# A change to a kernel

A Trainium2 kernel in Tile. Each change is traced through the code before it is run; then its result is given, and at the end why.

## The inputs

From the reference program:

~~~python
D_MODEL = 1024
BATCH = 1
SEQ = 256
DEPTH = 1
A_HEADS = 8
A_KV_HEADS = 2
A_HEAD_DIM = 64
IDX_HEADS = 8
IDX_DIM = 64
TOPK_MAX = 256
B_HEADS = 8
B_HEAD_DIM = 64
A_WIDTH = A_HEADS * A_HEAD_DIM
B_WIDTH = B_HEADS * B_HEAD_DIM
MIX_WIDTH = A_WIDTH + B_WIDTH
A_KV_WIDTH = A_KV_HEADS * A_HEAD_DIM
IDX_Q_WIDTH = IDX_HEADS * IDX_DIM
IN_SPLITS = (A_WIDTH, A_KV_WIDTH, A_KV_WIDTH, IDX_Q_WIDTH, IDX_DIM, IDX_HEADS,
             B_WIDTH, B_WIDTH, B_WIDTH, B_HEADS)
IN_COLS = sum(IN_SPLITS)
Q_BLOCK = 128
N_GROUPS = 4
EXPERTS_PER_GROUP = 8
N_EXPERTS = N_GROUPS * EXPERTS_PER_GROUP
TOPK_EXPERT = 2
D_FF_EXPERT = D_MODEL // 4
N_MOD = 6
EPS = 1e-6
HG_HEADS = 4
HG_KDIM = 128
HG_VDIM = 128
HG_WIDTH = HG_HEADS * HG_KDIM
CHUNK = 32
LRU_WIDTH = 512
LRU_BLOCKS = 8
LRU_BLOCK_DIM = LRU_WIDTH // LRU_BLOCKS
CONV_WIDTH = 4
LRU_C = 8.0
D_MIX = HG_WIDTH + LRU_WIDTH
D_IN = 4 * HG_WIDTH + 2 * LRU_WIDTH
D_FF = -(-8 * D_MODEL // (3 * 256)) * 256
def setup_inputs(seed=0):
    out = dict(first_inputs(seed))
    for name, value in second_inputs(seed + 1).items():
        if name != "x":
            out[name + "_2"] = value
    return out
def setup_inputs(seed=0):
    import zlib
    import numpy as np
    out = dict(_drawn_inputs(seed))
    spreads = {}
    factors = {'g_mix': 2.753,
     'g_out_a': 8.0,
     'g_out_b': 8.0,
     'g_ffn': 7.174,
     'b_group': 8.0,
     'b_router': 8.0,
     'g_final': 15.637,
     'mix_norm_w_2': 3.579,
     'hg_norm_w_2': 24.143,
     'lru_ba_2': 55.975,
     'lru_bx_2': 40.81,
     'ffn_norm_w_2': 13.013,
     'final_norm_w_2': 7.468,
     'conv_b_2': 5.985}
    for name, (base, spread) in spreads.items():
        noise = np.random.default_rng([zlib.crc32(name.encode()), seed]).standard_normal(out[name].shape)
        drawn = base * np.exp(spread * noise) if base else spread * noise
        out[name] = __import__('jax').numpy.asarray(drawn.astype(out[name].dtype))
    for name, factor in factors.items():
        out[name] = (out[name] * factor).astype(out[name].dtype)
    return out
~~~

## The kernel

This version passes the check below. Parts that the changes do not touch are left out, as marked.

~~~python
from contextlib import ExitStack
import concourse.bass as bass
import concourse.tile as tile
from concourse import mybir
from concourse._compat import with_exitstack
FT = mybir.dt.float32
FR = mybir.dt.float32r
BF = mybir.dt.bfloat16
I32 = mybir.dt.int32
AF = mybir.ActivationFunctionType
OP = mybir.AluOpType
AX = mybir.AxisListType
PSUM = bass.MemoryType.PSUM
T = 256
D = 1024
EPS = 1e-6
NEG = -(2.0 ** 100)
GONE = -3.0e38
# ... lines 19 to 30 stand in the diff
    pe, act, dve, pool = nc.tensor, nc.scalar, nc.vector, nc.gpsimd
    def dram(name, off, ap):
        a = A[name]
        return bass.AP(tensor=a.tensor, offset=a.offset + off, ap=ap)
    const = ctx.enter_context(tc.tile_pool(name="const", bufs=1))
    raw = ctx.enter_context(tc.tile_pool(name="raw", bufs=RAW1))
    ps = ctx.enter_context(tc.tile_pool(name="ps", bufs=8, space=PSUM))
    small = ctx.enter_context(tc.tile_pool(name="small", bufs=2))
    def bank(shape, name):
        return ps.tile(shape, FT, name=name, tag="bank")
    RAW = 2048
    trickle = []
    def load(name, shape, *src):
        n = 1
        for s in shape:
            n *= s
        t = raw.tile([128, RAW], FT, name=name, tag="raw")
        v = t[:, :n]
        if len(shape) == 2:
            v = v.rearrange("p (a b) -> p a b", a=shape[0])
        for i, s_ in enumerate(src):
            n = shape[0] // len(src)
            tc.keep_in_program_order(nc.sync.dma_start(v[:, n * i:n * i + n] if len(src) > 1 else v, s_))
        for _ in range(2):
            if trickle:
                dst, src_ = trickle.pop(0)
                tc.keep_in_program_order(nc.sync.dma_start(dst, src_))
# ... lines 58 to 62 left out
    def held(ins):
        if holding:
            tc.keep_in_program_order(ins)
# ... lines 66 to 68 left out
    def hilo(hi, lo, src, eng=dve):
        held(act.activation(hi, src, AF.Copy))
        held(eng.tensor_tensor(lo, src, f32(hi), op=OP.subtract))
    def split(src, name, n, eng=dve):
        hi = spl.tile([128, 1024], FR, name=name + "h", tag="hi")[:, :n]
        lo = spl.tile([128, 1024], FR, name=name + "l", tag="lo")[:, :n]
        hilo(hi, lo, src, eng)
        return hi, lo
    def held_pe(ins):
        if len(holding) > 1:
            tc.keep_in_program_order(ins)
    def mm(o, lhsT, rhs, start, stop):
        held_pe(pe.matmul(o, lhsT, rhs, start=start, stop=stop, skip_group_check=True))
    def warm(n):
        if n:
            p = bank([128, 128], "p_warm")
            for _ in range(n):
                tc.keep_in_program_order(
                    pe.matmul(p, ident, ones, start=True, stop=True, skip_group_check=True))
# ... lines 88 to 94 left out
    act.dma_start(bcol, dram("b_ada", 0, [[8, 128], [D, 6], [1, 8]]))
# ... lines 96 to 98 left out
    def ada_piece(v):
        w = wada.setdefault(v, [])
        q = len(w)
        w.append(load(f"wada{v}_{q}", (2, D), dram("w_ada", 2 * q * 6 * D + v * D,
                                                   [[8 * 6 * D, 128], [6 * D, 2], [1, D]])))
    WIN = 2896
    def win_load(c0, n):
        return [load_cols(f"win{c0}_{k}", "w_in", WIN, c0, n, 4 * k, 4) for k in range(2)]
    xt = const.tile([128, 2, D], FT, name="xt")
    modrow = const.tile([128, 2, D], FT, name="modrow")
# ... lines 109 to 111 left out
    raw2 = pr2.enter_context(tc.tile_pool(name="raw2", bufs=RING.count(2)))
# ... lines 113 to 115 left out
    a0 = p1.enter_context(tc.tile_pool(name="a0", bufs=1, side="right"))
# ... lines 117 to 125 left out
    for _ in range(4):
        ada_piece(0)
    tc.keep_in_program_order(nc.sync.dma_start(xt, dram("x", 0, [[D, 128], [128 * D, 2], [1, D]])))
    for _ in range(4):
        ada_piece(1)
    def small_load(dst, src):
        trickle.append((dst, src))
# ... lines 133 to 152 left out
    small_load(wst[:, 1:5], dram("w_router", 0, [[64, 128], [8 * D, 4], [1, 64]]))
# ... lines 154 to 156 left out
    for half in range(2):
        small_load(modrow[32 * half:32 * half + 1, 0, 0:512],
                          dram("b_ada", 2 * D + 512 * half, [[D, 1], [1, 512]]))
    small_load(modrow[0:1, 1], dram("b_ada", 5 * D, [[D, 1], [1, D]]))
# ... lines 161 to 169 left out
    for name in 'bq bq bk 2 2 bk bv bv 3 5 aq kv 2 2 3 3 aq 3 5 5 5 4 4 4 4'.split():
        if name == "kv":
            w_kv = load_cols("wkv", "w_in", WIN, 512, 256, 0, 8)
        elif name in COLS:
            c0, n = COLS[name]
            k = len(later[name])
            later[name].append(load_cols(f"win{c0}_{k}", "w_in", WIN, c0, n, 4 * k, 4))
        else:
            ada_piece(int(name))
    wo = []
    def wob_load():
        for i in range(2):
            wo.append(load(f"wob{i}", (2, D), dram("w_out", (512 + 256 * i) * D,
                                                  [[D, 128], [128 * D, 2], [1, D]])))
    ORDER = [[4 * q + c for c in range(4)] for q in range(NEXP // 4)]
    loads = [(e, k) for u in ORDER for k in "gud" for e in u]
    W, last = {}, []
    def load_experts(n):
        for _ in range(n):
            if not loads:
                return
            i = len(W)
# ... lines 192 to 198 stand in the diff
            if k == "d" and e in ORDER[-1]:
                last.append((v, name, e))
                if len(last) == 4:
                    for o, w in LAST:
                        for v_, n_, e_ in last:
                            tc.keep_in_program_order(
                                nc.sync.dma_start(v_[:, :, o:o + w],
                                                  dram(n_, e_ * D * 256 + o, [[2048, 128], [D, 2], [1, w]])))
            else:
                tc.keep_in_program_order(
                    nc.sync.dma_start(v, dram(name, e * D * 256, [[2048, 128], [shape[1], shape[0]], [1, shape[1]]])))
            W[e, k] = v
    def woa_load():
        for i in range(2):
            w = raw.tile([128, RAW], FT, name=f"woa{i}", tag="raw")
            v = w[:, :2048].rearrange("p (a b) -> p a b", a=2)
            for g in range(2):
                tc.keep_in_program_order(
                    nc.sync.dma_start(v[64 * g:64 * g + 64],
                                      dram("w_out", (g * 256 + 2 * i * 64) * D, [[D, 64], [64 * D, 2], [1, D]])))
            wo.append(v)
    ident = const.tile([128, 128], FT, name="ident")
    pool.memset(ident, 1.0)
    pool.affine_select(ident, ident, pattern=[[-1, 128]], base=0, channel_multiplier=1,
                       compare_op=OP.is_equal, fill=0.0)
    ident_b = const.tile([128, 128], BF, name="ident_b")
    dve.tensor_copy(ident_b, ident)
# ... lines 226 to 235 left out
    for o in range(2):
        dve.tensor_copy(dup[:, 64 * o:64 * o + 64], ident[:80, 0:64])
    maskb = a1.tile([128, 128], BF, name="maskb")
# ... lines 239 to 241 left out
    negsel = a1.tile([128, 8, 128], BF, name="negsel")
# ... lines 243 to 249 left out
    ali = a1.tile([128, 8, T], BF, name="ali")
# ... lines 251 to 254 left out
    trib = const.tile([128, 128], BF, name="trib")
# ... lines 256 to 258 left out
    oneb = const.tile([128, 128], BF, name="oneb")
# ... lines 260 to 267 left out
    cs = const.tile([128, 8], FT, name="cs")
    dve.tensor_mul(cs, sg, c8)
    csr = a1.tile([128, 8, 32], FT, name="csr")
    dve.tensor_copy(csr, cs[:, :, None].to_broadcast([128, 8, 32]))
    modcol = const.tile([128, 4, 8], FT, name="modcol")
    def ada(v):
# ... lines 274 to 286 left out
        if row:
            m = modrow[:, v // 3]
            dve.tensor_tensor(part, p, m[:, 0:512], op=OP.add)
            for half in range(2):
                p = bank([128, 512], "p_row")
                mm(p, selh[:, half, :], part, True, True)
                act.activation(m[:, 512 * half:512 * half + 512], p, AF.Copy)
        else:
            act.activation(part, p, AF.Copy)
# ... lines 296 to 301 left out
    def gate_row():
        m = modrow[:, 1]
        for q in range(4):
            for jj in range(2):
                w = wada[5][q][:, jj]
                act.activation(w, w, AF.Copy, scale=cs[:, 2 * q + jj:2 * q + jj + 1])
                pool.tensor_tensor(m, m, w, op=OP.add)
            yield
    def gate_row_end():
        m = modrow[:, 1]
        b = [bank([128, 512], "p_row") for _ in range(2)]
        for half in range(2):
            mm(b[half], ones, m[:, 512 * half:512 * half + 512], True, True)
        for half in range(2):
            act.activation(m[:, 512 * half:512 * half + 512], b[half], AF.Copy)
# ... lines 317 to 321 left out
    def rstd_of(ssq, n, name, post=None):
        t = small.tile(list(ssq.shape), FT, name=name + "s", tag="ns")
        held(act.activation(t, ssq, AF.Sqrt, bias=epsc[:, 0:1], scale=1.0 / n))
        r = post if post is not None else small.tile(list(ssq.shape), FT, name=name + "r", tag="nr")
        dve.reciprocal(r, t)
        return r
    def sumsq(src, name, junk):
        s = small.tile([128, 1], FT, name=name)
        act.activation(junk, src, AF.Square, accum_out=s)
        return s
    def transpose_block(src, banks, t):
        for j in range(8):
            pe.transpose(banks[j // 2][:, j % 2, t * 128:t * 128 + 128], src[:, j::8], ident)
    def transposes(src, by_column=False):
        out_ = [bank([128, 2, T], "p_tr") for _ in range(4)]
        if by_column:
            for j in range(8):
                for t in range(2):
                    pe.transpose(out_[j // 2][:, j % 2, t * 128:t * 128 + 128], src[:, t, j::8], ident)
        else:
            for t in range(2):
                transpose_block(src[:, t], out_, t)
        return out_
    def scaled(banks, scale, bias, hi, lo, keep):
        for j in range(8):
            p = banks[j // 2][:, j % 2]
            sc = scale[:, j:j + 1]
            if bias is None:
                act.activation(hi[:, j], p, AF.Copy, scale=sc)
                dve.scalar_tensor_tensor(lo[:, j], p, sc, f32(hi[:, j]), op0=OP.mult, op1=OP.subtract)
            else:
# ... lines 353 to 355 left out
                (dve if j % 2 else pool).tensor_tensor(lo[:, j], full, f32(hi[:, j]), op=OP.subtract)
    xn = prob1.rearrange("p (t a) b -> p t (a b)", t=2)
    g0, g1 = ada(0), ada(1)
    for _ in g0:
        pass
    for t in range(2):
        r = rstd_of(sumsq(xt[:, t], "ss", xn[:, t]), D, "rs")
        dve.tensor_scalar(xn[:, t], xt[:, t], r, None, op0=OP.mult)
    next(g1)
    xTb = [bank([128, 2, T], "p_tr") for _ in range(4)]
# ... lines 366 to 368 left out
    for _ in g1:
# ... lines 370 to 383 left out
    cumR = a1.tile([128, T], BF, name="cumR")
# ... lines 385 to 389 left out
    def proj_fm(w, dst, scale, perm=False):
        banks = []
        for jp in range(4):
            def cut(jp=jp):
                src = w[jp // 2][:, 2 * (jp % 2):2 * (jp % 2) + 2, :]
                if not perm:
                    return split(src.rearrange("p a b -> p (a b)"), "wi", 1024)
                hi = spl.tile([128, 1024], FR, name="wih", tag="hi")
                lo = spl.tile([128, 1024], FR, name="wil", tag="lo")
                for jj in range(2):
                    v = [x[:, jj * 512:jj * 512 + 512].rearrange("p (r g d) -> p r g d", r=4, g=2)
                         for x in (hi, lo)]
                    hilo(v[0], v[1], src[:, jj].rearrange("p (g r d) -> p r g d", g=2, r=4))
                return hi, lo
            def prod(hi, lo, jp=jp):
                if jp == 0:
                    banks.extend(bank([128, 2, T], "p_w") for _ in range(2))
# ... lines 407 to 412 left out
                if jp == 3:
                    for b in range(2):
                        act.activation(dst[:, 2 * b:2 * b + 2], banks[b], AF.Copy, scale=scale)
            yield cut, prod
    def proj_ik():
# ... lines 418 to 423 left out
        def prod(hi, lo):
# ... lines 425 to 427 left out
            act.activation(ikw, p, AF.Copy)
        yield cut, prod
    def proj_bv():
        pvb = []
        for jp in range(4):
# ... lines 433 to 435 left out
            def prod(hi, lo, jp=jp):
                if jp == 0:
                    pvb.extend(bank([128, 512], "p_bv") for _ in range(2))
# ... lines 439 to 444 left out
                if jp == 3:
                    for t in range(2):
                        act.activation(bv[:, t], pvb[t], AF.Copy)
            yield cut, prod
    def proj_kv():
        pk = []
        for jq in range(2):
            def cut(jq=jq):
                return split(w_kv[:, 4 * jq:4 * jq + 4, :].rearrange("p a b -> p (a b)"), "wkv", 1024)
            def prod(hi, lo, jq=jq):
# ... lines 455 to 461 left out
                if jq == 1:
                    act.activation(akv, pk[0], AF.Copy)
            yield cut, prod
    trb, add_outs = [], []
    def turn_x(t):
        b = [bank([128, 4, 128], "p_tr") for _ in range(2)]
        for j in range(8):
            held_pe(pe.transpose(b[j // 4][:, j % 4], xt[:, t, j::8], ident))
# ... lines 470 to 478 left out
    def proj_out(part_, oh, ol, rs):
        acc, kept = [], []
        for r in range(4):
            def cut(r=r):
                return split(wo[2 * part_ + r // 2][:, r % 2], "wo", 1024)
            def prod(hi, lo, r=r):
                if r == 0:
                    acc.extend([bank([128, 512], "p_wo") for _ in range(2)] for _ in range(2))
# ... lines 487 to 513 left out
    def forget():
        p = bank([128, T], "p_dup")
        mm(p, dup, ikw, True, True)
        act.activation(ikT, p, AF.Copy)
        p = bank([128, 2, 80], "p_iwt")
        for t in range(2):
            pe.transpose(p[:, t], ikw[:, t * 128:t * 128 + 128], ident[:80, :80])
# ... lines 521 to 530 left out
        dve.scalar_tensor_tensor(lf, z, 0.0, na, op0=OP.min, op1=OP.subtract)
        yield
        p = bank([8, T], "p_lft")
        for t in range(2):
            pe.transpose(p[:, t * 128:t * 128 + 128], lf[:, t], ident)
# ... lines 536 to 539 left out
        dve.tensor_tensor(rest, cum, cumR[0:8], op=OP.subtract)
        dve.tensor_copy(cumR[32:40], rest)
        dve.tensor_tensor(cumR[64:72], rest, cumR[32:40], op=OP.subtract)
        yield
        p = bank([128, 2, 8], "p_cq")
        for t in range(2):
            pe.transpose(p[:, t], cum[:, t * 128:t * 128 + 128], ident[:8, :8])
# ... lines 547 to 549 left out
    def indexer(t):
# ... lines 551 to 557 left out
        rl = prob1 if t else a0.tile([128, 8, n], FT, name="rl", tag="P0")
        banks = [bank([128, hpb, n], "p_dot") for _ in range(nb)]
# ... lines 560 to 584 left out
        sb = a1.tile([128, n], BF, name=f"selb{t}")
# ... lines 586 to 588 left out
    def attn(kind, t):
# ... lines 590 to 593 left out
        if kind == "a" and t == 0:
            p = bank([128, 2, 128], "p_av")
            for t_ in range(2):
                pe.transpose(p[:, t_], akv[:, 1, t_ * 128:t_ * 128 + 128], ident)
            dve.tensor_copy(av, p)
        banks = [bank([128, hpb, n], "p_sc") for _ in range(nb)]
        for k in range(4):
            for o in range(2):
# ... lines 602 to 604 left out
                if kind == "a":
                    mm(d, aqT[rs_, k, ts], akv[rs_, 0, 0:n], True, False)
                    mm(d, ident_b, ali[:, i, T - n:], False, False)
                    mm(d, ident_b, sel[t], False, True)
                else:
                    mm(d, bqT[rs_, k, ts], bkT[rs_, k, 0:n], True, False)
                    mm(d, negsel[:, 2 * k + o], cumR[:, 0:n], False, False)
                    mm(d[:, ts], ident_b, maskb, False, True)
        P = prob1 if t else a0.tile([128, 8, n], FT, name=kind + "P", tag="P0")
# ... lines 614 to 617 left out
        for i, b in enumerate(banks):
            s = slice(i * hpb, (i + 1) * hpb)
            dve.tensor_reduce(mx[:, s], b, axis=AX.X, op=OP.max)
            if kind == "a":
                dve.tensor_scalar(bias[:, s], mx[:, s], -1.0, None, op0=OP.mult)
            else:
                s_ = cumq[:, t].rearrange("p o k -> p (o k)")[:, s]
                dve.tensor_tensor(mx[:, s], mx[:, s], s_, op=OP.add)
                dve.tensor_tensor(bias[:, s], s_, mx[:, s], op=OP.subtract)
            for k in range(hpb):
                h = i * hpb + k
                act.activation(P[:, h], b[:, k], AF.Exp, bias=bias[:, h:h + 1], accum_out=sm[:, h:h + 1])
            if t == 0 or i % 2:
                yield
        for g in range(2):
            g4 = slice(4 * g, 4 * g + 4)
            dve.reciprocal(rc[:, g4], sm[:, g4])
            dve.tensor_tensor(P[:, g4], P[:, g4], rc[:, g4, None].to_broadcast([128, 4, n]), op=OP.mult)
            yield
        PT = a1.tile([128, t + 1, 8, 128], FT, name=kind + "PT", tag="PT", bufs=1)
        for g in range(2):
            for kb in range(t + 1):
                b = bank([128, 4, 128], "p_pt")
                for i in range(4):
                    pe.transpose(b[:, i], P[:, 4 * g + i, kb * 128:kb * 128 + 128], ident)
                if kb or g:
                    act.activation(PT[:, kb, 4 * g:4 * g + 4], b, AF.Copy)
# ... lines 645 to 679 left out
    def tick(n):
# ... lines 681 to 687 left out
        for _ in range(n):
# ... lines 689 to 706 left out
    st = proj_fm(w_iq, iqT, 1.0)
# ... lines 708 to 711 left out
    def loads1():
        wob_load()
        woa_load()
        load_experts(len(RING) - RING.count(3))
        yield
    def turn_rows():
        p_rows = bank([128, 64], "p_rows")
        pe.transpose(p_rows, rows, ident[:64, :64])
# ... lines 720 to 728 left out
    def router_weights():
# ... lines 730 to 739 left out
        mm(p, rbb, ident[:36, :36], True, True)
# ... lines 741 to 744 left out
    work = {"i": st, "k": proj_ik(), "q": proj_fm(w_bq, bqT, 0.125), "b": proj_fm(w_bk, bkT, 1.0), "v": proj_bv(),
            "a": proj_fm(w_aq, aqT, 0.125, perm=True), "n": proj_kv(), "o": proj_out(0, obT, obL, rsb),
            "F": forget(), "X": indexer(1), "Y": indexer(0), "B": attn("b", 0), "C": attn("b", 1),
            "D": attn("a", 0), "E": attn("a", 1), "2": ada(2), "3": ada(3), "4": ada(4), "5": gate_row(),
            "G": gate_out(0), "H": gate_out(1), "T": turn_rows(), "W": loads1(), "R": rstd_b(), "S": rstd_a(),
            "Z": router_weights()}
    p_ = None
    for c in "iiqikqqFqXFXbbYYbbvY5TXXF22XY25XY5v5vYXYXv2BWBa2aaBYBnGB3BC33CCCC3BCanB3C!CR4D4D4D4E4DDDEoEHoEoDEoDEEESZpppp":
        if c == "!":
            flush()
        elif c == "p":
            if p_ is None:
                p_ = proj_out(1, *oa, rsa)
            main([next(p_)], 0)
        elif c.islower():
            main([next(work[c])], 0)
        else:
            next(work[c])
    assert all(next(g, None) is None for g in work.values())
    assert next(p_, None) is None
    flush()
    oaT, oaL = oa
    rbr = const_["rbr"]
# ... lines 768 to 773 stand in the diff
    iota1 = m1.tile([128, 2 * SLOTS], FT, name="iota1")
    pool.iota(iota1, pattern=[[1, 2 * SLOTS]], base=1, channel_multiplier=0,
              allow_small_or_imprecise_dtypes=True)
    gone = m1.tile([128, 2, NEXP], FT, name="gone", tag="gone")
    selb = m1.tile([128, 2, NEXP], BF, name="selb")
    pos1 = m1.tile([128, 2, NEXP], FT, name="pos1")
    rs2 = m1.tile([128, 2], FT, name="rs2")
    ss2 = m1.tile([128, 2, 2], FT, name="ss2")
    q2 = m1.tile([128, 2], FT, name="q2")
    gmx = m1.tile([128, 2], FT, name="gmx")
# ... lines 784 to 794 stand in the diff
    def square(t, half):
        held(act.activation(xn2[:, t, halves[half]], xt[:, t, halves[half]], AF.Square,
                            accum_out=ss2[:, t, half:half + 1]))
    def rstd(t, step):
        if step == 0:
            held(dve.tensor_scalar(q2[:, t:t + 1], ss2[:, t, 0:1], 1.0 / D, EPS, op0=OP.mult, op1=OP.add))
            held(act.activation(ss2[:, t, 1:2], ss2[:, t, 1:2], AF.Sqrt, bias=q2[:, t:t + 1], scale=1.0 / D))
        else:
            held(dve.reciprocal(rs2[:, t:t + 1], ss2[:, t, 1:2]))
    def normed(t):
        held(act.activation(xn2[:, t], xt[:, t], AF.Copy, scale=rs2[:, t:t + 1]))
    def turned(t, half):
        if half:
            held(act.activation(xh[t][1], trb[t][1], AF.Copy))
        else:
            held(dve.tensor_copy(xh[t][0], trb[t][0]))
    def logits(t):
        lgb[t] = bank([128, 36], "p_lg")
        for j in range(8):
            mm(lgb[t], xh[t][j // 4][:, j % 4], wr[:, j], j == 0, j == 7)
    def groups(t):
        l_ = lg[:, t]
        m_, f_, c_, d_ = gmx[:, t:t + 1], gfi[:, t:t + 1], gsel[:, t, 0], gsel[:, t, 1]
        held(dve.scalar_tensor_tensor(l_, lgb[t], rs2[:, t:t + 1], rbr, op0=OP.mult, op1=OP.add))
        held(dve.tensor_reduce(m_, l_[:, 0:4], axis=AX.X, op=OP.max))
        held(dve.scalar_tensor_tensor(c_, l_[:, 0:4], m_, rev, op0=OP.is_equal, op1=OP.mult))
        held(dve.tensor_reduce(f_, c_, axis=AX.X, op=OP.max))
        held(dve.tensor_scalar(d_, c_, f_, -2.0e38, op0=OP.not_equal, op1=OP.mult))
    def experts(t):
        held(dve.tensor_tensor(le32[:, t].rearrange("p (g e) -> p g e", g=4),
                               lg[:, t, 4:36].rearrange("p (g e) -> p g e", g=4),
                               gsel[:, t, 1, :, None].to_broadcast([128, 4, 8]), op=OP.add))
        held(dve.max(top[:, t], le32[:, t]))
        held(dve.tensor_copy(top2[:, t, 0:2], top[:, t, 0:2]))
        held(dve.match_replace(gone[:, t], top2[:, t], le32[:, t], GONE))
        held(dve.tensor_scalar(selb[:, t], gone[:, t], GONE, None, op0=OP.is_equal))
    def rank(t):
        if t:
            mm(pos_[:, 1], oneb, selb[:, 0], False, False)
        mm(pos_[:, t], trib, selb[:, t], t == 0, True)
    def places(t):
# ... lines 836 to 848 stand in the diff
    rstd(0, 0)
    rstd(0, 1)
    add_out(1, 0)
    turned(0, 0)
    normed(0)
    turned(0, 1)
    add_out(1, 1)
    logits(0)
    trb.append(turn_x(1))
    square(1, 0)
    square(1, 1)
    rstd(1, 0)
    groups(0)
    turned(1, 0)
    turned(1, 1)
    rstd(1, 1)
    normed(1)
    warm(5)
    logits(1)
    experts(0)
    rank(0)
    warm(3)
    places(0)
    gather_t(0)
    warm(2)
    groups(1)
    experts(1)
    rank(1)
    places(1)
    warm(0)
    gather_t(1)
# ... lines 880 to 897 stand in the diff
                j = 4 * jq + jj
                if jj % 2:
                    act.activation(xg[:, j], b[:, jj], AF.Identity, bias=bf_[:, j:j + 1], scale=af[:, j:j + 1])
                else:
                    dve.tensor_scalar(xg[:, j], b[:, jj], af[:, j:j + 1], bf_[:, j:j + 1],
# ... lines 903 to 908 stand in the diff
    counts = m1.tile([128, 2, NEXP], FT, name="counts", tag="gone")[:, 0]
    dve.tensor_copy(counts, p)
    nv = m1.tile([128, 2, 2], FT, name="nv")
    dve.tensor_scalar(nv[:, 0], gmx, -1.0, None, op0=OP.mult)
    dve.tensor_scalar(nv[:, 1], top[:, :, 0], -1.0, None, op0=OP.mult)
    pg = m1.tile([128, 2], FT, name="pg")
    w1 = m1.tile([128, 2], FT, name="w1")
    comb = le32
    for t in range(2):
        act.activation(gsel[:, t, 0], lg[:, t, 0:4], AF.Exp, bias=nv[:, 0, t:t + 1], accum_out=pg[:, t:t + 1])
        act.activation(w1[:, t:t + 1], top[:, t, 1:2], AF.Exp, bias=nv[:, 1, t:t + 1])
        act.activation(comb[:, t], le32[:, t], AF.Exp, bias=nv[:, 1, t:t + 1])
    dve.tensor_scalar(w1, w1, 1.0, None, op0=OP.add)
    dve.tensor_tensor(w1, w1, pg, op=OP.mult)
# ... lines 923 to 928 stand in the diff
    dve.tensor_tensor(top1[:, nu:nu + 1], top1[:, 0:1], top1[:, nu - 1:nu], op=OP.max)
    dve.tensor_scalar(top1[:, nu:nu + 1], top1[:, nu:nu + 1], float(SLOTS), None, op0=OP.add)
    dve.tensor_reduce(top1[:, nu + 1:nu + 2], top1[:, 1:nu + 1], axis=AX.X, op=OP.max)
    cnti = m1.tile([128, nu + 2], I32, name="cnti")
    dve.tensor_copy(cnti, top1)
    class Unit:
        pass
    def gate_up(st, k):
        if k == "g":
            st.b = bank([128, 512], "p_gu")
        o = 0 if k == "g" else 256
        for j in range(8):
            for c, e in enumerate(st.es):
                s0 = SLOTS * c
                mm(st.b[SLOTS * c:SLOTS * c + SLOTS, o:o + 256], XG[st.u][:, j, s0:s0 + SLOTS], W[e, k][:, j],
                   j == 0 and o == 0, j == 7)
    def slots(st):
# ... lines 946 to 964 stand in the diff
        b = bank([128, 2, 128], "p_at")
        for f in range(2):
            pe.transpose(b[:, f, :st.n], st.s[:st.n, f::2], ident[:st.n, :st.n])
        st.aT = m1.tile([128, 2, 128], FT, name="aT", tag="aT", bufs=2)
        act.activation(st.aT[:, :, :st.n], b[:, :, :st.n], AF.Copy)
    def down(st, pieces=HALVES):
        for o, w in pieces:
            hs = slice(o, o + w)
            b = bank([128, 512], "p_dn")[:, :w]
            for f in range(2):
                for c, e in enumerate(st.es):
                    cs_ = slice(SLOTS * c, SLOTS * c + SLOTS)
                    mm(b[cs_], st.aT[:, f, cs_], W[e, "d"][:, f, hs], f == 0, f == 1)
            yf = m1.tile([128, 512], FT, name="yf", tag="yf", bufs=YF)[:st.n, :w]
            held(dve.scalar_tensor_tensor(yf, b[:st.n], st.cs[:st.n], modrow[:st.n, 1, hs], op0=OP.mult, op1=OP.mult))
            st.y[o] = yf
    def scatter(st, pieces=HALVES):
        for o, w in pieces:
            for t in range(2):
                hs = slice(o, o + w)
                b = bank([128, 512], "p_sc")[:, :w]
                mm(b, st.PT[:st.n, t], st.y[o], True, True)
                held(dve.tensor_add(xt[:, t, hs], xt[:, t, hs], b))
    def fallback():
        rv = nc.values_load(cnti[0:1, nu + 1:nu + 2])
        with tc.If(rv > 2 * SLOTS):
            over = m1.tile([128, 2, NEXP], FT, name="over", tag="gone")
            for cap, es in ((1, slice(0, 4)), (2, slice(4, NEXP - 4)), (1, slice(NEXP - 4, NEXP))):
                dve.scalar_tensor_tensor(over[:, :, es], pos1[:, :, es], float(cap * SLOTS), comb[:, :, es],
# ... lines 994 to 1004 stand in the diff
            def quarter(name, e, i, n):
                w = m1.tile([128, 512], FT, name="f_w", tag="yf", bufs=YF).rearrange("p (a b) -> p a b", b=n)
                pool.dma_start(w, dram(name, e * D * 256 + i * 512, [[2048, 128], [n, 512 // n], [1, n]]))
                return w
            for e in range(NEXP):
                b = [bank([128, 512], "f_gu") for _ in range(2)]
                for name, o in (("w_gate", 0), ("w_up", 256)):
                    for i in range(4):
                        w = quarter(name, e, i, 256)
                        for t in range(2):
                            for jj in range(2):
                                j = 2 * i + jj
                                mm(b[t][:, o:o + 256], h2f[j][:, t * 128:t * 128 + 128], w[:, jj],
                                   j == 0 and o == 0, j == 7)
                aT = []
                for t in range(2):
                    s_ = m1.tile([128, 512], FT, name="f_s", tag="yf", bufs=YF)[:, :256]
                    act.activation(s_, b[t][:, 0:256], AF.Silu)
                    dve.scalar_tensor_tensor(s_, s_, over[:, t, e:e + 1], b[t][:, 256:512],
                                             op0=OP.mult, op1=OP.mult)
                    p = bank([128, 2, 128], "f_t")
                    for f in range(2):
                        pe.transpose(p[:, f], s_[:, f::2], ident)
                    aT.append(m1.tile([128, 2, 128], FT, name="f_a", tag="aT", bufs=2))
                    act.activation(aT[t], p, AF.Copy)
                p = [[bank([128, 512], "f_d") for _ in range(2)] for _ in range(2)]
# ... lines 1031 to 1035 left out
                for t in range(2):
                    for half in range(2):
                        hs = slice(half * 512, half * 512 + 512)
                        y_ = m1.tile([128, 512], FT, name="f_y", tag="yf", bufs=YF)
                        dve.tensor_mul(y_, p[t][half], modrow[:, 1, hs])
                        dve.tensor_add(xt[:, t, hs], xt[:, t, hs], y_)
    def norm_row(i, n):
        for half in range(2):
            s = slice(half * 512, half * 512 + 512)
            tc.keep_in_program_order(
                pool.dma_start(modrow[0:1, i, s], dram(n, 512 * half, [[D, 1], [1, 512]])))
# ... lines 1047 to 1049 left out
            act.activation(modrow[:, i, s], p, AF.Copy)
            yield
    def constants2():
# ... lines 1053 to 1056 left out
        dve.tensor_tensor(le[:, 0], lb0, lm, op=OP.subtract)
        dve.tensor_tensor(le[:, 1], lb1, lm, op=OP.subtract)
# ... lines 1059 to 1087 left out
    def prepare(u):
        es = ORDER[u]
        onehot(u, pos1[:, :, es[0]:es[0] + 4], iota1[:, 0:SLOTS])
        gather(u)
    def branch(st):
        rv = nc.values_load(cnti[0:1, st.u:st.u + 1])
        with tc.If(rv > SLOTS):
            x = Unit()
            x.u, x.es, x.n, x.y = NEXP + st.u, st.es, st.n, {}
            onehot(x.u, pos1[:, :, st.es[0]:st.es[0] + 4], iota1[:, SLOTS:])
            gather(x.u)
            gate_up(x, "g")
            gate_up(x, "u")
            silu(x)
            slots(x)
            turn(x)
            down(x)
            scatter(x)
    units = []
    for u, es in enumerate(ORDER):
        st = Unit()
# ... lines 1109 to 1132 stand in the diff
                pool.dma_start(gr[8 * i:8 * i + 8], dram(n, 0, [[128, 8], [1, 128]]))
        if k == 2:
            lb, oml, sp8 = constants2()
            p = bank([128, 24], "p_gg")
            pe.transpose(p, gr, ident[:24, :24])
            gcols = const.tile([128, 24], FT, name="gcols")
            dve.tensor_copy(gcols, p)
            gg = const.tile([128, 8], FT, name="gg")
            dve.tensor_mul(gg, gcols[:, 0:8], gcols[:, 8:16])
            nr = norm_row(0, "g_final")
        if 2 <= k <= 5:
            next(nr)
    pr2.close()
    spl = ctx.enter_context(tc.tile_pool(name="spl3", bufs=3, reuse_waits="tile"))
    xp = ctx.enter_context(tc.tile_pool(name="xp", bufs=2, reuse_waits="tile"))
    s2s = small.tile([128, 2], FT, name="s2s")
    s1s = small.tile([128, 2], FT, name="s1s")
    q = const.tile([128, 2], FT, name="q")
    r12 = const.tile([128, 2], FT, name="r12")
    Xh = xp.tile([128, 8, T], FR, name="Xh", tag="X")
    Xl = xp.tile([128, 8, T], FR, name="Xl", tag="X")
    tc.keep_in_program_order(act.activation(small.tile([128, 1], FT, name="nt"), epsc[:, 0:1], AF.Sqrt))
    def features(src, js, g):
        for j0 in js[::2]:
            n = min(2, js[-1] + 1 - j0)
            p = bank([128, 2, T], "p_tr")
            for t in range(2):
                for j in range(j0, j0 + n):
                    held_pe(pe.transpose(p[:, j - j0, t * 128:t * 128 + 128], src[:, t, 128 * j:128 * j + 128], ident))
            for j in range(j0, j0 + n):
                held(act.activation(Xh[:, j], p[:, j - j0], AF.Copy, scale=g[:, j:j + 1]))
                held(dve.scalar_tensor_tensor(Xl[:, j], p[:, j - j0], g[:, j:j + 1], f32(Xh[:, j]),
                                              op0=OP.mult, op1=OP.subtract))
    def w2_load(c0):
        w = []
        for k in range(2):
            n = 2 if c0 == 512 and k == 0 else 1
            src = [dram("w_in_2", (4 * k + 4 * i // n) * 128 * 3072 + c0,
                        [[3072, 128], [128 * 3072, 4 // n], [1, 512]]) for i in range(n)]
            w.append(load(f"w2_{c0}_{k}", (4, 512), *src))
# ... lines 1173 to 1177 left out
    def fm2(w, done, on_pool=()):
        banks = []
        for jp in range(4):
            def prod(hi, lo, jp=jp):
                if jp == 0:
                    banks.extend(bank([128, 2, T], "p_w2") for _ in range(2))
# ... lines 1184 to 1192 left out
    st = fm2(w_f, lambda b: fbanks.extend(b), (0,1,))
# ... lines 1194 to 1209 left out
    b1 = p3.enter_context(tc.tile_pool(name="b1", bufs=1, reuse_waits="tile"))
    wo2 = {i: load(f"wo2_{i}", (2, D), dram("w_out_2", 256 * i * D, [[D, 128], [128 * D, 2], [1, D]]))
           for i in (2, 3, 0, 1)}
    DFF = 2816
    wffn = []
    for fg in range(11):
        src = [[2 * DFF, 128], [128 * 2 * DFF, 8], [1, 256]]
        wffn.append((load(f"wgt{fg}", (8, 256), dram("w_gate_up_2", 256 * fg, src)),
                     load(f"wup{fg}", (8, 256), dram("w_gate_up_2", DFF + 256 * fg, src)),
                     load(f"wdn{fg}", (2, D), dram("w_down_2", 256 * fg * D, [[D, 128], [128 * D, 2], [1, D]]))))
    def tm2(w, done, on_pool=()):
        banks = []
        for jp in range(4):
            def prod(hi, lo, jp=jp):
                if jp == 0:
                    banks.extend(bank([128, 512], "p_w2") for _ in range(2))
# ... lines 1226 to 1251 left out
    def decay():
# ... lines 1253 to 1273 left out
        dve.tensor_tensor(ks.rearrange("p h (c s) -> p (h c) s", s=32),
                          b3[:, :, 31:32].to_broadcast([128, 32, 32]), b3, op=OP.subtract)
# ... lines 1276 to 1288 left out
    def after_v(banks):
        for t in range(2):
            act.activation(v_[:, t], banks[t], AF.Copy, scale=r12[:, t:t + 1])
    scT = b1.tile([128, 2, 4, 128], FT, name="scT")
    kst = b1.tile([128, 2, 4, 128], FT, name="kst")
    def chunks():
# ... lines 1295 to 1298 left out
        for t in range(2):
            ts = slice(t * 128, t * 128 + 128)
            b = bank([128, 4, 128], "p_ks")
            for h in range(4):
                pe.transpose(b[:, h], ks[:, h, ts], ident)
            act.activation(kst[:, t], b, AF.Copy)
# ... lines 1305 to 1387 left out
    def hg_out():
        qd, sg2 = HG["qd"], HG["sg"]
        for t in range(2):
# ... lines 1391 to 1403 left out
            dve.tensor_reduce(s4, o_, axis=AX.X, op=OP.add)
# ... lines 1405 to 1411 left out
        for t in range(2):
            ts = slice(t * 128, t * 128 + 128)
            b = bank([128, 4, 128], "p_ot")
            for h in range(4):
                pe.transpose(b[:, h], HG["og", t][:, h], ident)
            ot = b1.tile([128, 4, 128], FT, name="ot", tag="tm", bufs=3)
            act.activation(ot, b, AF.Copy, scale=col("hg_norm_w_2"))
# ... lines 1419 to 1422 left out
    def out2():
# ... lines 1424 to 1436 left out
        for n_, c in enumerate((4, 5, 6, 7, 0, 1, 2, 3)):
            def prod(hi, lo, n_=n_, c=c):
                if n_ == 0:
                    acc.extend([bank([128, 512], "p_acc") for _ in range(2)] for _ in range(2))
# ... lines 1441 to 1452 left out
    def gate_up2(fg):
        banks = []
        n_ = 0
        for jq in range(2):
            for k in range(2):
                def prod(hi, lo, jq=jq, k=k, n_=n_):
                    if n_ == 0:
                        banks.extend(bank([128, 2, T], "p_gu") for _ in range(2))
# ... lines 1461 to 1466 left out
                    if n_ == 3:
                        for fi in range(2):
                            sl = b1.tile([128, T], FT, name="sl2", tag="sl2", bufs=2)
                            dve.tensor_tensor(sl, banks[fi][:, 0], rB5, op=OP.mult)
                            act.activation(sl, sl, AF.Silu)
                            dve.tensor_tensor(sl, sl, banks[fi][:, 1], op=OP.mult)
                            a_ = b1.tile([128, 2, T], FR, name="a_", tag="tm", bufs=3)
                            hilo(a_[:, 0], a_[:, 1], sl)
# ... lines 1475 to 1479 left out
    def down2(fg):
        for fi in range(2):
            def prod(hi, lo, fi=fi):
                f = 2 * fg + fi
                if f == 0:
                    acc2.extend([bank([128, 512], "p_acc") for _ in range(2)] for _ in range(2))
# ... lines 1486 to 1493 left out
    def over_tokens(r, rB=None):
        d = b1.tile([128, 2, 128], FT, name="diag", tag="tm", bufs=3)
        for t in range(2):
            dve.tensor_scalar(d[:, t], ident, r[:, t:t + 1], None, op0=OP.mult)
# ... lines 1498 to 1501 left out
        held(act.activation(rB, p, AF.Copy))
# ... lines 1503 to 1505 left out
    def stats():
# ... lines 1507 to 1514 left out
        act.activation(q, q, AF.Sqrt, bias=epsc[:, 1:2], scale=1.0 / D)
        act.activation(r1, s1s, AF.Sqrt, bias=epsc[:, 0:1], scale=1.0 / D)
# ... lines 1517 to 1545 left out
    work = {"f": st, "q": fm2(w_q, after_q), "x": fm2(w_x, after_x), "l": fm2(w_lg, after_lg),
            "v": tm2(w_v, after_v), "g": tm2(w_g, after_g), "w": out2(),
            "S": stats(), "D": decay(), "L": lru(), "C": chunks(), "O": lru_out(), "H": hg_out(),
# ... lines 1549 to 1555 left out
    assert all(next(g, None) is None for g in work.values())
    Xh = xp.tile([128, 8, T], FR, name="Xh", tag="X")
    Xl = xp.tile([128, 8, T], FR, name="Xl", tag="X")
# ... lines 1559 to 1561 left out
    def stats5():
        jk = b1.tile([128, 7, 512], FT, name="jk", tag="SS").rearrange("p a b -> p (a b)")
        for t in range(2):
            act.activation(jk[:, t * D:t * D + D], xt[:, t], AF.Square, accum_out=q[:, t:t + 1])
            yield
        act.activation(q, q, AF.Sqrt, bias=epsc[:, 0:1], scale=1.0 / D)
# ... lines 1568 to 1570 left out
    st = gate_up2(0)
# ... lines 1572 to 1595 left out
    tc.keep_in_program_order(act.activation(small.tile([128, 1], FT, name="nt"), epsc[:, 0:1], AF.Sqrt))
# ... lines 1597 to 1602 left out
    def rstd(t):
        held(dve.tensor_scalar(q[:, t:t + 1], ss[:, t, 0:1], 1.0 / D, EPS, op0=OP.mult, op1=OP.add))
        r = ss[:, t, 1:2]
        held(act.activation(r, r, AF.Sqrt, bias=q[:, t:t + 1], scale=1.0 / D))
# ... lines 1607 to 1609 left out
    def times_r(t, half):
        held(act.activation(og_[:, t, half], og_[:, t, half], AF.Copy, scale=ss[:, t, 1:2]))
    def store(t, half, eng):
        tc.keep_in_program_order(eng.dma_start(
            bass.AP(tensor=out.tensor, offset=out.offset + t * 128 * D + half * 512, ap=[[D, 128], [1, 512]]),
# ... lines 1615 to 1638 left out
def kernel(**inputs):
# ... lines 1640 to 1645 left out
    for name in _INS:
        a = np.ascontiguousarray(inputs[name])
        arrays[f"in_{name}_dram"] = a
        A[name] = nc.dram_tensor(f"in_{name}_dram", a.shape, mybir.dt.from_np(a.dtype),
                                 kind="ExternalInput").ap()
    out = nc.dram_tensor("out_0_dram", (1, T, D), FT, kind="ExternalOutput").ap()
# ... lines 1652 to 1655 left out
~~~

## The check

Each version is built for the chip and then run in the instruction-level simulator with its race detector on. The run must end, and the outputs must be finite and agree with the reference within bounds. A version can fail by a data race, a semaphore race, a deadlock, NaN or inf, wrong values, a read of memory that it has not written, or a refusal by the build. The simulator fills memory that was never written with NaN and refuses most reads of bytes that still belong to an earlier tile. Tile gives a tile its slot at its first write; tiles of one tag take their slots in the order in which the code first writes them, while other ready work may be reordered; a deadlock over slots is found when the kernel is built.

## Change 1, to the kernel above

~~~diff
--- before.py
+++ after.py
@@ -19,12 +19,11 @@
 SLOTS = 32
 NEXP = 32
 YF = 2
-XGB = 1
+XGB = 2
 RAW1 = 11
 HALVES = ((0, 512), (512, 512))
 LAST = ((0,512),(512,384),(896,128))
-RING = [1, 1, 2, 2, 1, 1, 1, 1, 1, 2, 1, 1, 2, 2, 1, 1, 3, 3, 3, 3, 3, 3]
-RING2 = [1, 1, 2, 2, 1, 1, 1, 1, 1, 2, 1, 1, 2, 2, 1, 1, 3, 3, 3, 3, 3, 3]
+RING = [1, 1, 2, 2, 1, 1, 1, 1, 1, 2, 1, 1, 2, 2, 1, 1, 3, 3, 3, 3, 3]
 @with_exitstack
 def tile_block(ctx: ExitStack, tc: tile.TileContext, A, out):
     nc = tc.nc
@@ -192,7 +191,7 @@
             e, k = loads.pop(0)
             name = {"g": "w_gate", "u": "w_up", "d": "w_down"}[k]
             shape = (2, D) if k == "d" else (8, 256)
-            n = RING[i] if i < len(RING) else RING2[(i - len(RING)) % len(RING2)]
+            n = RING[i % len(RING)]
             pool_, tag = (raw, "raw") if n == 1 else (raw2, "raw2") if n == 2 else (raw3, "raw3")
             t = pool_.tile([128, RAW], FT, name=f"e{k}", tag=tag)
             v = t.rearrange("p (a b) -> p a b", a=shape[0])
@@ -768,6 +767,7 @@
     p1.close()
     m1 = p2.enter_context(tc.tile_pool(name="m1", bufs=1, side="right", reuse_waits="tile"))
     raw3 = p2.enter_context(tc.tile_pool(name="raw3", bufs=RING.count(3), side="right", reuse_waits="tile"))
+    xn2 = raw3.tile([128, RAW], FT, name="xn2", tag="raw3").rearrange("p (t d) -> p t d", t=2)
     load_experts(RING.count(3))
     lg = m1.tile([128, 2, 36], FT, name="lg")
     le32 = m1.tile([128, 2, NEXP], FT, name="le32", tag="le32")
@@ -784,11 +784,11 @@
     gsel = m1.tile([128, 2, 2, 4], FT, name="gsel")
     gfi = m1.tile([128, 2], FT, name="gfi")
     top = m1.tile([128, 2, 8], FT, name="top")
-    xn2 = m1.tile([128, 2, D], FT, name="xn2", tag="xn2")
+    xn3 = m1.tile([128, 3, 2, 8, 128], BF, name="xn3")
     xh = [m1.tile([128, 8, 128], FT, name="h2", tag="xg", bufs=XGB).rearrange("p (a j) n -> p a j n", a=2),
           [m1.tile([128, 4, 128], FT, name="h2", tag="yf", bufs=YF) for _ in range(2)]]
     xh[0] = [xh[0][:, 0], xh[0][:, 1]]
-    P0 = m1.tile([128, 2, 4, SLOTS], FT, name="Pq", tag="Pq", bufs=2)
+    P0 = m1.tile([128, 2, 4, SLOTS], FT, name="P0", tag="sl")
     pos_ = bank([128, 2, NEXP], "p_pos")
     halves = [slice(0, 512), slice(512, 1024)]
     lgb = [None, None]
@@ -836,13 +836,22 @@
         held(dve.scalar_tensor_tensor(pos1[:, t], pos_[:, t], 1.0, selb[:, t], op0=OP.add, op1=OP.mult))
         held(dve.tensor_tensor(P0[:, t], iota1[:, None, 0:SLOTS].to_broadcast([128, 4, SLOTS]),
                                pos1[:, t, 0:4, None].to_broadcast([128, 4, SLOTS]), op=OP.is_equal))
-    PP, XG = {0: P0.rearrange("p t e s -> p t (e s)")}, {}
+    PP, XG = {}, {}
+    P0f = P0.rearrange("p t e s -> p t (e s)")
     xgb = [bank([128, 4, 128], "p_xg") for _ in range(2)]
     def gather_t(t):
-        gather_mm(0, xgb, t, 128)
-    def gather_mm(u, banks, t, n):
         for j in range(8):
-            mm(banks[j // 4][:, j % 4], xn2[:, t, j::8], PP[u][:, t], t == 0 and j % 4 == 0, t == 1)
+            mm(xgb[j // 4][:, j % 4], xn2[:, t, j::8], P0f[:, t], t == 0 and j % 4 == 0, t == 1)
+    def gather_mm(u, banks, t):
+        for j in range(8):
+            for i in range(3):
+                mm(banks[j // 4][:, j % 4], xn3[:, i, t, j], PP[u][:, t],
+                   t == 0 and j % 4 == 0 and i == 0, t == 1 and i == 2)
+    def cut3(src, parts):
+        act.activation(parts[0], src, AF.Copy)
+        dve.tensor_tensor(src, src, parts[0], op=OP.subtract)
+        act.activation(parts[1], src, AF.Copy)
+        dve.tensor_tensor(parts[2], src, parts[1], op=OP.subtract)
     holding += [True, True]
     square(0, 0)
     square(0, 1)
@@ -880,18 +889,18 @@
     del holding[:]
     def onehot(u, pos, slot):
         n = pos.shape[2]
-        P = m1.tile([128, 2, 4, SLOTS], FT, name="Pq", tag="Pq", bufs=2)[:, :, 0:n]
+        P = m1.tile([128, 2, 4, SLOTS], BF, name="Pq", tag="Pq", bufs=3)[:, :, 0:n]
         for t in range(2):
             dve.tensor_tensor(P[:, t], slot[:, None, :].to_broadcast([128, n, SLOTS]),
                               pos[:, t, :, None].to_broadcast([128, n, SLOTS]), op=OP.is_equal)
         PP[u] = P.rearrange("p t e s -> p t (e s)")
     def gather(u, banks=None):
-        n = PP[u].shape[2]
+        n = 4 * SLOTS
         xg = m1.tile([128, 8, 128], FT, name="xg", tag="xg", bufs=XGB)[:, :, 0:n]
         if not banks:
             banks = [bank([128, 4, 128], "p_xg")[:, :, 0:n] for _ in range(2)]
             for t in range(2):
-                gather_mm(u, banks, t, n)
+                gather_mm(u, banks, t)
         for jq in range(2):
             b = banks[jq]
             for jj in range(4):
@@ -903,6 +912,9 @@
                                       op0=OP.mult, op1=OP.add)
         XG[u] = xg
     gather(0, xgb)
+    onehot(0, pos1[:, :, 0:4], iota1[:, 0:SLOTS])
+    for t in range(2):
+        cut3(xn2[:, t].rearrange("p (n j) -> p j n", j=8), [xn3[:, i, t] for i in range(3)])
     p = bank([128, NEXP], "p_cnt")
     mm(p, oneb, selb[:, 0], True, False)
     mm(p, oneb, selb[:, 1], False, True)
@@ -923,6 +935,12 @@
     dve.reciprocal(w1, w1)
     for t in range(2):
         dve.scalar_tensor_tensor(comb[:, t], comb[:, t], w1[:, t:t + 1], selb[:, t], op0=OP.mult, op1=OP.mult)
+    comb3 = m1.tile([128, 2, NEXP, 3], BF, name="comb3")
+    crest = m1.tile([128, 2, NEXP], FT, name="crest")
+    dve.tensor_copy(comb3[:, :, :, 0], comb)
+    dve.tensor_tensor(crest, comb, comb3[:, :, :, 0], op=OP.subtract)
+    dve.tensor_copy(comb3[:, :, :, 1], crest)
+    dve.tensor_tensor(comb3[:, :, :, 2], crest, comb3[:, :, :, 1], op=OP.subtract)
     nu = len(ORDER)
     top1 = m1.tile([128, nu + 2], FT, name="top1")
     dve.tensor_reduce(top1[:, 0:nu], counts.rearrange("p (u e) -> p u e", u=nu), axis=AX.X, op=OP.max)
@@ -946,19 +964,18 @@
         P = PP[st.u]
         b = bank([128, 2, 128], "p_pw")
         for t in range(2):
-            pe.transpose(b[:st.n, t], P[:, t], ident)
+            mm(b[:st.n, t], P[:, t], ident_b, t == 0, t == 1)
         st.PT = m1.tile([128, 2, 128], FT, name="PTs", tag="PTs", bufs=2)
         act.activation(st.PT[:st.n], b[:st.n], AF.Copy)
-        b = bank([128, 1], "p_cs")
+        b = bank([128, 3], "p_cs")
         for t in range(2):
             for c, e in enumerate(st.es):
                 s0 = SLOTS * c
-                w = comb[:, t, e:e + 1]
-                mm(b[SLOTS * c:SLOTS * c + SLOTS], P[:, t, s0:s0 + SLOTS], w, t == 0, t == 1)
+                mm(b[SLOTS * c:SLOTS * c + SLOTS], P[:, t, s0:s0 + SLOTS], comb3[:, t, e], t == 0, t == 1)
         st.cs = m1.tile([128, 1], FT, name="cslot", bufs=2)
-        dve.tensor_copy(st.cs[:st.n], b[:st.n])
+        dve.tensor_reduce(st.cs[:st.n], b[:st.n], axis=AX.X, op=OP.add)
     def silu(st):
-        st.s = m1.tile([128, 256], FT, name="sl")
+        st.s = m1.tile([128, 256], FT, name="sl", tag="sl")
         act.activation(st.s[:st.n], st.b[:st.n, 0:256], AF.Silu)
         dve.tensor_tensor(st.s[:st.n], st.s[:st.n], st.b[:st.n, 256:512], op=OP.mult)
     def turn(st):
@@ -994,11 +1011,12 @@
                                          op0=OP.is_gt, op1=OP.mult)
             banks = [bank([128, 2, T], "p_tr") for _ in range(4)]
             for t in range(2):
-                transpose_block(xn2[:, t], banks, t)
-            h2f = m1.tile([128, 4, T], FT, name="f_h", tag="xg", bufs=XGB)
-            h2f = [h2f[:, j] for j in range(4)]
-            for tag in ("Pq", "PTs"):
-                h2f += [m1.tile([128, T], FT, name="f_h", tag=tag, bufs=2) for _ in range(2)]
+                for j in range(8):
+                    for i in range(3):
+                        mm(banks[j // 2][:, j % 2, t * 128:t * 128 + 128], xn3[:, i, t, j], ident_b,
+                           t == 0 and j % 2 == 0 and i == 0, t == 1 and i == 2)
+            h2f = [m1.tile([128, 4, T], FT, name="f_h", tag="xg", bufs=XGB) for _ in range(2)]
+            h2f = [h[:, j] for h in h2f for j in range(4)]
             for j in range(8):
                 dve.tensor_scalar(h2f[j], banks[j // 2][:, j % 2], af[:, j:j + 1], bf_[:, j:j + 1],
                                   op0=OP.mult, op1=OP.add)
@@ -1109,24 +1127,31 @@
         st.u, st.es, st.n, st.y = u, es, SLOTS * len(es), {}
         units.append(st)
     for k, st in enumerate(units):
+        free = 0 < k < nu - 1
+        n = len(st.es)
         gate_up(st, "g")
-        load_experts(len(st.es))
+        if not free:
+            load_experts(n)
         gate_up(st, "u")
-        load_experts(len(st.es))
+        if not free:
+            load_experts(n)
         silu(st)
         if k == 0:
             gate_row_end()
+        if k == 3:
+            fallback()
+        if k < nu - 1:
+            prepare(k + 1)
         slots(st)
         turn(st)
-        if 0 < k < nu - 1:
-            branch(st)
         if st is not units[-1]:
             down(st)
-            load_experts(len(st.es))
+            if not free:
+                load_experts(n)
             scatter(st)
-            if k == 0:
-                fallback()
-            prepare(k + 1)
+            if free:
+                branch(st)
+                load_experts(3 * n)
         if k == 0:
             gr = modrow[0:24, 0, 0:128]
             for i, n in enumerate(("g_final", "mix_norm_w_2", "ffn_norm_w_2")):
~~~

### Trace

1. Hunks in order.
- `XGB` 1 to 2; `RING2` removed; `RING` shrinks from 22 to 21 entries, so raw3 has 5 slots.
- `n = RING[i % len(RING)]`: pool choice per expert load.
- `xn2` moves from m1 into tag raw3.
- New bf16 `xn3`; `P0` takes tag "sl".
- `gather_t` uses `P0f`; `gather_mm` does three bf16 matmuls per j; new `cut3`.
- `onehot` output becomes bf16, tag Pq, bufs 3.
- `gather` fixes n = 128.
- New `onehot(0)` and `cut3` after `gather(0, xgb)`.
- New `comb3`, `crest`.
- `slots`: matmul with `ident_b` instead of transpose; a [128,3] bank and a reduce.
- `silu` names tag "sl".
- `fallback`: rebuilds from `xn3`; two `h2f` tiles of tag xg.
- Unit loop reordered: loads, `fallback` at k=3, `prepare(k+1)` before `slots`, `branch` after `scatter`.

2. Ring counts. The new list holds 1 at indices 0,1,4,5,6,7,8,10,11,14,15, which is 11 and equals `RAW1`. It holds 2 at indices 2,3,9,12,13 (5) and 3 at indices 16 to 20 (5). `loads1` issues 21 − 5 = 16 loads, i = 0..15. `load_experts(5)` issues i = 16..20. Load i has unit i//12 and kind g, u, d in blocks of four. Each tag's slot count equals its count per period, so load i waits at most for the release of load i−21.

3. Can `xn2` block raw3? Six tiles (`xn2` and loads 16..20) share five slots. The loads are written first in code, at `load_experts(RING.count(3))`. The first write to `xn2` comes later, in `square(0, 0)`: `act.activation(xn2[:, t, halves[half]], ...)`. The `tile()` call precedes the loads, but a slot is given at the first write, and tiles of one tag are first written in code order.

4. Who frees a raw3 slot? Loads 16..19 are unit 1's u weights (12..15 are g, 16..19 are u), and load 20 is unit 1's first d weight.
- `XG[1]` comes from `prepare(1)`, through `gather_mm`, which reads `xn3`.
- `xn3` is written by `cut3(xn2[:, t]...)`, and `xn2` needs its slot for `square` and `normed`.
- `PP[1]` also depends on `pos1`, which comes from `rs2`, which comes from `ss2`, the `accum_out` of the same `square` instruction.
- Load 20 is read in `down(units[1])`, further along the same chain.

So all five slots go to tiles whose release needs `xn2` written, and `xn2` is the sixth in write order.

5. Does an earlier write give `xn2` its slot first? The line that follows the allocation is `load_experts`, with nothing between them. Inside it, i = 16: `k` is "u", so the else branch runs `dma_start(v, ...)` at once. For i = 20, `k == "d"` but e = 4 is not in `ORDER[-1]`, so this DMA is also immediate. The five first writes are therefore in code before any write to `xn2`, in the order 16, 17, 18, 19, 20, `xn2`. With bufs = 5, `xn2` waits for the release of one of the five. The cycle is: `square` waits on a raw3 slot, the slot waits on `gate_up(1,"u")`, that waits on `XG[1]`, and `XG[1]` waits on `square`. No ordering of other ready work breaks it. In the earlier version `xn2` had its own tag in m1, and raw3 had six slots for six loads, so removing that tag is what creates the wait.

6. Later ring trips, for completeness.
- k=0 is not free and issues 12 loads, i = 21..32. Load 21 reuses load 0's slot after `gate_up(0,"g")`. Loads 21..24 need 0..3 (g of unit 0). Loads 25..28 need 4..7 (u). Loads 29..32 need 8..11 (d), issued after `down`.
- k=1 issues i = 33..44 after `branch`. These need 12..23, all unit 1 weights, whose last readers are inside the branch.
- Unit 2 needs loads 24..35, all issued by the end of k=1.
- k=5 issues 81..92 and k=6 issues 93..95, which include unit 7's last d loads.
- Loads 92..95 are deferred until `len(last) == 4`. Load 95 needs load 74 (unit 6), which is released by then.

This part closes on the i−21 rule.

7. Tag "sl", one slot. `P0` is 2·4·32 fp32 = 1024 B, and `st.s` is also 1024 B. `P0` is last read in `gather_t(1)`, before the first `silu`. `PP[0]` now comes from `onehot(0, ...)`, so `slots(0)` does not keep `P0` alive. No cycle arises here.

8. Tags xg (2 slots) and Pq (3 slots).
- At k, `prepare(k+1)` writes `XG[k+1]` after `gate_up(k,"u")` has finished with `XG[k]`.
- `branch(k)` needs one more xg tile while `XG[k+1]` is live, which makes two.
- `fallback` at k=3 comes before `prepare(4)` and after the last read of `XG[3]`, so both slots are free for the two `h2f` tiles.
- Pq holds `PP[k]`, `PP[k+1]` and the branch tile, at most three.
- PSUM in `fallback` at k=3: `st.b` was last read in `silu`, so the four `p_tr` banks fit, and the later 2+1+4 banks fit in eight.

9. PSUM flags.
- In `slots`, t=0 starts and clears the bits of the bank. The t=1 matmul writes columns 128..255 with clear bits and overwrites, as the Trainium skill's page "PSUM — Partial Sum Buffer" states for a matmul without the first flag.
- The `p_cs` groups each sit in their own 32-partition quadrant, each started at t=0.
- `gather_mm` starts once per bank (j%4 = 0, i = 0, t = 0). Fresh columns overwrite, and later terms add.
- In `fallback`, each bank starts at t=0, even j, i=0, with disjoint columns per (j, t).

All four use the flags soundly.

10. Values and operands. Both matmul operands are bf16 in every new product (`xn3` with `PP` or `ident_b`, `P` with `ident_b` or `comb3`). One-hot entries are exact in bf16. Three bf16 parts carry about 24 mantissa bits. `cut3` views `xn2` as "p (n j) -> p j n", so `xn3[:, i, t, j]` equals the old `xn2[:, t, j::8]`. It overwrites `xn2` only after `gather_t(1)`, and the remaining printed readers use `xn3`. `comb3` is written after `comb` is final and before `slots(0)`. The rebinding of `n` in the `gr` loop comes after its last use in that trip.

11. Space per partition. Additions: `xn3` 12288 B, xg +4096, Pq 1536 against 2048 before, `comb3` 384, `crest` 256. Removals: `xn2` 8192 and one raw3 slot 8192. The net change is +128 B. The full total cannot be formed from the printed lines.

12. Weighing. The slot cycle of steps 3 to 5 holds on every schedule, given that first writes within a tag follow code order. A deadlock over slots is found at build, before any simulation. The space growth is small and ranks below it. The forecast is a deadlock on tag raw3, at the first write to `xn2`.

Verdict before the run: it deadlocks (chance of passing: 12 in 100).

### Result

The version deadlocked.

~~~text
DeadlockException: Deadlock detected!
Tile xn2_1840 (needed by I-1873, InstActivation from kernel.py::796) is waiting for a slot of tag 'raw3' of pool 'raw3' (bufs=5); all of that tag's slots are held by ed_1849, eu_1841, eu_1843, eu_1845, eu_1847.
Tile ed_2062 (needed by I-2063, InstDMACopy from kernel.py::208) is waiting for a slot of tag 'raw' of pool 'raw' (bufs=11); all of that tag's slots are held by ed_1045, ed_1049, ed_1051, eg_1029, eg_1031, eg_1057, eg_1059, eu_1037, eu_1039, eu_1041, eu_1043.
If the tiles on a line above must be live at the same time, raise bufs= for their tag or give some of them another tag.
  line 1677, in kernel: with tile.TileContext(nc) as tc:
~~~

## Trying a fix

Steps 3 to 5 found it: `eu_1841` to `eu_1847` and `ed_1849` are loads 16 to 20, ahead of `xn2_1840`. The line on `ed_2062` follows from it. Load 20 must come after `cut3`, the last printed use of `xn2`, so that five slots suffice.

~~~diff
--- before.py
+++ after.py
@@ -769,5 +769,5 @@
     raw3 = p2.enter_context(tc.tile_pool(name="raw3", bufs=RING.count(3), side="right", reuse_waits="tile"))
     xn2 = raw3.tile([128, RAW], FT, name="xn2", tag="raw3").rearrange("p (t d) -> p t d", t=2)
-    load_experts(RING.count(3))
+    load_experts(RING.count(3) - 1)
     lg = m1.tile([128, 2, 36], FT, name="lg")
     le32 = m1.tile([128, 2, NEXP], FT, name="le32", tag="le32")
@@ -916,4 +916,5 @@
     for t in range(2):
         cut3(xn2[:, t].rearrange("p (n j) -> p j n", j=8), [xn3[:, i, t] for i in range(3)])
+    load_experts(1)
     p = bank([128, NEXP], "p_cnt")
     mm(p, oneb, selb[:, 0], True, False)
~~~

Loads 16 to 19 take four `raw3` slots and `xn2` the fifth. Load 20 waits only for `cut3`, which no weight load blocks, and is issued before unit 1 needs it. Load 21 still opens the unit loop, so the later trips keep their counts. No space is added by the patch. What remains is the change's own growth of 128 bytes against an unprinted total, and faults the build never reached, in the bf16 products or `fallback`. Chance of passing: 80 in 100.

The patched version passed the check.

The pass confirms that the slot cycle is gone and that the space fits; the patched version was not run on a chip. It cures the fault and gives up no part of the change: load 20 needed the slot of `xn2` anyway. "must come after `cut3`" holds of its transfer; in code it need only follow the first write of `xn2`. "which no weight load blocks" holds of the expert loads; the `w_out` loads likely feed `xt` earlier.

## Why change 1 failed

The deciding rule is the check's: a tile gets its slot at its first write, not at `tile()`, and tiles of one tag get theirs in the order of the code. At least one of the tiles that fill a tag must therefore be releasable without the tile that comes after them. Before the change `xn2` had its own tag in m1, and six loads met six raw3 slots, so neither waited for the other.

On a chip. The build stops while the instructions are being ordered, so no program exists and nothing reaches a chip.

The trace in hindsight. Steps 3 to 5 decided it.

Step 2's "load i waits at most for the release of load i−21" is false for raw3, because `xn2` is a sixth tile there. In the failing order `xn2` would take the first slot freed by loads 16 to 20, so load 37 would need one more release, that of another of these loads or of `xn2` itself. In the patched version load 20 waits on `xn2`, and load 37 waits at most on load 16 (i−21) again. Step 6 rests on that rule.

The space total that step 11 left open and the slot counts of step 8 are settled by the patched version's build.

To carry over. When a tile moves into a tag that other tiles share, list the tag's tiles in order of first write, not of `tile()` call. Then check that at least one of the tiles filling the slots can be released without the tile that comes after them.
